# A change to a kernel

A Trainium2 kernel in Tile. Each change is traced through the code before it is run; then its result is given, and at the end why.

## The reference

~~~python
import jax, jax.numpy as jnp
from jax import lax
import numpy as np
D_MODEL = 2048
BATCH = 1
SEQ = 256
DEPTH = 1
CHUNK = 64
Q_BLOCK = 128
N_BRANCH = 3
D_RNN = D_MODEL // 2
N_RNN_BLOCKS = 8
RNN_BLOCK = D_RNN // N_RNN_BLOCKS
CONV_WIDTH = 4
LRU_C = 8.0
N_HEADS = 8
HEAD_DIM = 128
D_ATTN = N_HEADS * HEAD_DIM
D_POOL = D_MODEL // 2
POOL_WINDOWS = (2, 4, 8, 16)
N_POOL_GROUPS = 4
POOL_GROUP = D_POOL // N_POOL_GROUPS
D_FF = ((-(-8 * D_MODEL // 3) + 255) // 256) * 256
NORM_EPS = 1e-6
IN_SIZES = (D_RNN, D_RNN, D_ATTN, D_ATTN, D_ATTN, N_HEADS, D_POOL, N_BRANCH * D_MODEL)
D_IN = D_RNN * 2 + D_ATTN * 3 + N_HEADS + D_POOL + N_BRANCH * D_MODEL
kernel_name = "hybrid_rglru_fox_pool_block"
def rms_norm(x, g):
    xf = x.astype(jnp.float32)
    y = xf * lax.rsqrt(jnp.mean(xf * xf, axis=-1, keepdims=True) + NORM_EPS)
    return (y * g.astype(jnp.float32)).astype(x.dtype)
def split_columns(p):
    offsets = []
    acc = 0
    for s in IN_SIZES[:-1]:
        acc += s
        offsets.append(acc)
    return jnp.split(p, offsets, axis=-1)
def causal_depthwise_conv(u, w, b):
    S = u.shape[1]
    up = jnp.pad(u, ((0, 0), (CONV_WIDTH - 1, 0), (0, 0)))
    out = b + up[:, 0:S] * w[0]
    for k in range(1, CONV_WIDTH):
        out = out + up[:, k:k + S] * w[k]
    return out
def rg_lru(u, w_r, b_r, w_i, b_i, lam):
    B, S, _ = u.shape
    ub = u.reshape(B, S, N_RNN_BLOCKS, RNN_BLOCK)
    r = jax.nn.sigmoid(jnp.einsum('bsnc,ncd->bsnd', ub, w_r).reshape(B, S, D_RNN) + b_r)
    i = jax.nn.sigmoid(jnp.einsum('bsnc,ncd->bsnd', ub, w_i).reshape(B, S, D_RNN) + b_i)
    log_a = (LRU_C * r.astype(jnp.float32)) * jax.nn.log_sigmoid(lam.astype(jnp.float32))
    a = jnp.exp(log_a)
    b_in = jnp.sqrt(-jnp.expm1(2.0 * log_a)) * (i * u).astype(jnp.float32)
    def combine(left, right):
        a1, b1 = left
        a2, b2 = right
        return a1 * a2, a2 * b1 + b2
    _, h = lax.associative_scan(combine, (a, b_in), axis=1)
    return h.astype(u.dtype)
def forgetting_attention(q, k, v, f_logit):
    B, S, H, Dh = q.shape
    nb = S // Q_BLOCK
    scale = Dh ** -0.5
    F = jnp.cumsum(jax.nn.log_sigmoid(f_logit.astype(jnp.float32)), axis=1).transpose(0, 2, 1)
    k_h = k.transpose(0, 2, 1, 3)
    v_h = v.transpose(0, 2, 1, 3)
    q_blocks = q.reshape(B, nb, Q_BLOCK, H, Dh).transpose(1, 0, 3, 2, 4)
    F_blocks = F.reshape(B, H, nb, Q_BLOCK).transpose(2, 0, 1, 3)
    k_pos = jnp.arange(S)
    def one_block(args):
        qb, Fq, blk = args
        s = jnp.einsum('bhqd,bhkd->bhqk', qb, k_h, preferred_element_type=jnp.float32) * scale
        s = s + Fq[..., None] - F[:, :, None, :]
        q_pos = blk * Q_BLOCK + jnp.arange(Q_BLOCK)
        s = jnp.where(q_pos[:, None] >= k_pos[None, :], s, -jnp.inf)
        p = jax.nn.softmax(s, axis=-1)
        return jnp.einsum('bhqk,bhkd->bhqd', p.astype(v_h.dtype), v_h)
    o = lax.map(one_block, (q_blocks, F_blocks, jnp.arange(nb)))
    return o.transpose(1, 0, 3, 2, 4).reshape(B, S, H * Dh)
def multiscale_pool(u, w_pool, scale):
    B, S, _ = u.shape
    uf = u.astype(jnp.float32).reshape(B, S, N_POOL_GROUPS, POOL_GROUP)
    cs = jnp.cumsum(uf, axis=1)
    t = jnp.arange(1, S + 1, dtype=jnp.float32)
    outs = []
    for g, w in enumerate(POOL_WINDOWS):
        c = cs[:, :, g]
        lagged = jnp.pad(c, ((0, 0), (w, 0), (0, 0)))[:, :S]
        cnt = jnp.minimum(t, w)[None, :, None]
        outs.append((c - lagged) / cnt - uf[:, :, g])
    pooled = jnp.stack(outs, axis=2).astype(u.dtype)
    y = jnp.einsum('bsgc,gcd->bsgd', pooled, w_pool).reshape(B, S, D_POOL)
    return y * scale
def hybrid_layer(x, g_mix, w_in, b_forget, conv_w, conv_b, w_rg, b_rg, w_ig, b_ig, lru_lambda,
                 w_pool, pool_scale, w_branch_rnn, w_branch_attn, w_branch_pool, w_out,
                 g_ffn, w_ffn_in, w_ffn_out):
    B, S, _ = x.shape
    h = rms_norm(x, g_mix)
    rnn_x, rnn_y, q, k, v, f_logit, pool_in, gate_logits = split_columns(h @ w_in)
    u = causal_depthwise_conv(rnn_x, conv_w, conv_b)
    y_a = jax.nn.gelu(rnn_y) * rg_lru(u, w_rg, b_rg, w_ig, b_ig, lru_lambda)
    y_b = forgetting_attention(q.reshape(B, S, N_HEADS, HEAD_DIM),
                               k.reshape(B, S, N_HEADS, HEAD_DIM),
                               v.reshape(B, S, N_HEADS, HEAD_DIM),
                               f_logit + b_forget)
    y_c = multiscale_pool(pool_in, w_pool, pool_scale)
    gates = jax.nn.sigmoid(gate_logits.astype(jnp.float32)).astype(x.dtype).reshape(B, S, N_BRANCH, D_MODEL)
    merged = (gates[:, :, 0] * (y_a @ w_branch_rnn)
              + gates[:, :, 1] * (y_b @ w_branch_attn)
              + gates[:, :, 2] * (y_c @ w_branch_pool))
    x = x + merged @ w_out
    h2 = rms_norm(x, g_ffn)
    gate, up = jnp.split(h2 @ w_ffn_in, 2, axis=-1)
    return x + (jax.nn.silu(gate) * up) @ w_ffn_out
def setup_inputs(seed: int = 0) -> dict:
    key = jax.random.key(seed)
    ks = jax.random.split(key, 24)
    f32 = jnp.float32
    nrm = lambda k, shape, s: jax.random.normal(k, shape, f32) * s
    a8 = jax.random.uniform(ks[10], (DEPTH, D_RNN), f32, 0.9, 0.999)
    a = a8 ** (1.0 / LRU_C)
    lru_lambda = jnp.log(a) - jnp.log1p(-a)
    return {
        "x": jax.random.normal(ks[0], (BATCH, SEQ, D_MODEL), f32),
        "g_mix": 1.0 + nrm(ks[1], (DEPTH, D_MODEL), 0.05),
        "w_in": nrm(ks[2], (DEPTH, D_MODEL, D_IN), D_MODEL ** -0.5),
        "b_forget": jax.random.uniform(ks[3], (DEPTH, N_HEADS), f32, 1.0, 4.0),
        "conv_w": nrm(ks[4], (DEPTH, CONV_WIDTH, D_RNN), CONV_WIDTH ** -0.5),
        "conv_b": nrm(ks[5], (DEPTH, D_RNN), 0.02),
        "w_rg": nrm(ks[6], (DEPTH, N_RNN_BLOCKS, RNN_BLOCK, RNN_BLOCK), RNN_BLOCK ** -0.5),
        "b_rg": nrm(ks[7], (DEPTH, D_RNN), 0.02),
        "w_ig": nrm(ks[8], (DEPTH, N_RNN_BLOCKS, RNN_BLOCK, RNN_BLOCK), RNN_BLOCK ** -0.5),
        "b_ig": nrm(ks[9], (DEPTH, D_RNN), 0.02),
        "lru_lambda": lru_lambda,
        "w_pool": nrm(ks[11], (DEPTH, N_POOL_GROUPS, POOL_GROUP, POOL_GROUP), POOL_GROUP ** -0.5),
        "pool_scale": 1.0 + nrm(ks[12], (DEPTH, D_POOL), 0.1),
        "w_branch_rnn": nrm(ks[13], (DEPTH, D_RNN, D_MODEL), D_RNN ** -0.5),
        "w_branch_attn": nrm(ks[14], (DEPTH, D_ATTN, D_MODEL), D_ATTN ** -0.5),
        "w_branch_pool": nrm(ks[15], (DEPTH, D_POOL, D_MODEL), D_POOL ** -0.5),
        "w_out": nrm(ks[16], (DEPTH, D_MODEL, D_MODEL), D_MODEL ** -0.5),
        "g_ffn": 1.0 + nrm(ks[17], (DEPTH, D_MODEL), 0.05),
        "w_ffn_in": nrm(ks[18], (DEPTH, D_MODEL, 2 * D_FF), D_MODEL ** -0.5),
        "w_ffn_out": nrm(ks[19], (DEPTH, D_FF, D_MODEL), D_FF ** -0.5),
        "g_final": 1.0 + nrm(ks[20], (D_MODEL,), 0.05),
    }
def reference(x, g_mix, w_in, b_forget, conv_w, conv_b, w_rg, b_rg, w_ig, b_ig, lru_lambda,
              w_pool, pool_scale, w_branch_rnn, w_branch_attn, w_branch_pool, w_out,
              g_ffn, w_ffn_in, w_ffn_out, g_final):
    for l in range(DEPTH):
        x = hybrid_layer(x, g_mix[l], w_in[l], b_forget[l], conv_w[l], conv_b[l], w_rg[l], b_rg[l],
                         w_ig[l], b_ig[l], lru_lambda[l], w_pool[l], pool_scale[l],
                         w_branch_rnn[l], w_branch_attn[l], w_branch_pool[l], w_out[l],
                         g_ffn[l], w_ffn_in[l], w_ffn_out[l])
    return rms_norm(x, g_final)
_drawn_inputs = setup_inputs
def setup_inputs(seed=0):
    import zlib
    import numpy as np
    out = dict(_drawn_inputs(seed))
    spreads = {}
    factors = {'b_rg': 63.911, 'b_ig': 40.289}
    for name, (base, spread) in spreads.items():
        noise = np.random.default_rng([zlib.crc32(name.encode()), seed]).standard_normal(out[name].shape)
        drawn = base * np.exp(spread * noise) if base else spread * noise
        out[name] = __import__('jax').numpy.asarray(drawn.astype(out[name].dtype))
    for name, factor in factors.items():
        out[name] = (out[name] * factor).astype(out[name].dtype)
    return out
~~~

## The kernel

This version passes the check below. Lines that stand in the diff are not repeated here, as marked.

~~~python
from contextlib import ExitStack
import concourse.bass as bass
import concourse.tile as tile
from concourse import mybir
from concourse._compat import with_exitstack
F32 = mybir.dt.float32
# ... lines 7 to 13 stand in the diff
KD = D // P
DB = 1024
KB = DB // P
H = 8
FF = 5632
NF = FF // P
EPS = 1e-6
WIN = (2, 4, 8, 16)
PADW = 16
# ... lines 23 to 28 stand in the diff
def block_kernel(ctx: ExitStack, tc: tile.TileContext, xT, vec,
                 wvf, wqk, wxy, wpi, wgate, wri, wpool, wbr, wout, wffi, wffo, out):
    nc = tc.nc
    V, S, G, PE = nc.vector, nc.scalar, nc.gpsimd, nc.tensor
    const = ctx.enter_context(tc.tile_pool(name="const", bufs=1))
    raw_p = ctx.enter_context(tc.tile_pool(name="raw", bufs=3))
    hl_p = ctx.enter_context(tc.tile_pool(name="hl", bufs=4))
    acc_p = ctx.enter_context(tc.tile_pool(name="acc", bufs=4, space=bass.MemoryType.PSUM))
    aux_p = ctx.enter_context(tc.tile_pool(name="aux", bufs=4, space=bass.MemoryType.PSUM))
    hT_p = ctx.enter_context(tc.tile_pool(name="hT", bufs=1))
    sm = ctx.enter_context(tc.tile_pool(name="sm", bufs=2))
    def acc():
        return acc_p.tile([P, 512], F32, name="acc")
    def aux(dt=F32):
        return aux_p.tile([P, 512], dt, name="aux")
    def load(src, n):
        r = raw_p.tile([P, RAW], F32, name="raw")
        nc.sync.dma_start(r[:, :n], src)
        return r
# ... lines 48 to 55 stand in the diff
        return [split(r, i * n, n) for i in range(parts)]
    def mm_t(ps, hi, lo, rhs, nk, first, last):
        for k in range(nk):
            w = slice(k * P, (k + 1) * P)
# ... lines 60 to 120 stand in the diff
    def log_sigmoid(dst, z, n, nm):
        ab = const.tile([P, n], F32, name=nm + "ab")
        w = const.tile([P, n], F32, name=nm + "w")
        a = const.tile([P, n], F32, name=nm + "a")
        V.scalar_tensor_tensor(ab, z, -1.0, z, ALU.mult, ALU.max)
        S.activation(ab, ab, AF.Exp, scale=-1.0)
        V.tensor_scalar_add(w, ab, 2.0)
        V.reciprocal(w, w)
        V.tensor_mul(ab, ab, w)
        V.tensor_mul(w, ab, ab)
        V.tensor_scalar_mul(a, w, 1.0 / 17.0)
        for c in (15, 13, 11, 9, 7, 5, 3):
            V.scalar_tensor_tensor(a, a, 1.0 / c, w, ALU.add, ALU.mult)
# ... lines 134 to 182 stand in the diff
    G.affine_select(out=ident_f, in_=ident_f, compare_op=ALU.not_equal, fill=1.0, base=0,
                    pattern=[[-1, P]], channel_multiplier=1)
    G.tensor_copy(ident, ident_f)
    mask = at_p.tile([P, 3 * P], F32, name="mask", bufs=1)
    G.memset(mask, 0.0)
    for c in (0, 2):
        G.affine_select(out=mask[:, c * P:(c + 1) * P], in_=mask[:, c * P:(c + 1) * P],
                        compare_op=ALU.is_ge, fill=MASKED, base=0, pattern=[[-1, P]],
                        channel_multiplier=1)
    tri = at_p.tile([P, 2, T], F32, name="tri", bufs=1)
    G.memset(tri, 1.0)
# ... lines 194 to 211 stand in the diff
        return hl
    off = (0, P)
    def scores(h, q, k):
        sc = aux()
        for t in range(2):
            n = (t + 1) * P
            o = sc[:, off[t]:off[t] + n]
            tq = slice(t * P, (t + 1) * P)
            tl = slice(T + t * P, T + (t + 1) * P)
# ... lines 221 to 228 stand in the diff
        pl = at_p.tile([P, 3 * P], F32R, name="pl")
        for t in range(2):
            c = slice(off[t], off[t] + (t + 1) * P)
            V.tensor_tensor_reduce(out=ns[:, c], in0=sc[:, c], in1=mask[:, c], scale=-1.0,
                                   scalar=3e38, op0=ALU.add, op1=ALU.min, accum_out=st[:, t:t + 1])
            S.activation(ns[:, c], ns[:, c], AF.Exp, bias=st[:, t:t + 1], scale=-1.0,
                         accum_out=st[:, 2 + t:3 + t])
        V.reciprocal(st[:, 4:6], st[:, 2:4])
        for t in range(2):
            c = slice(off[t], off[t] + (t + 1) * P)
            S.activation(ph[:, c], ns[:, c], AF.Copy, scale=st[:, 4 + t:5 + t])
            V.scalar_tensor_tensor(pl[:, c], ns[:, c], st[:, 4 + t:5 + t], ph[:, c].bitcast(F32),
                                   ALU.mult, ALU.subtract)
        return ph, pl
    def transposed(ph, pl):
        pT = []
        for nm, src in (("pTh", ph), ("pTl", pl)):
            tp = aux(F32R)
            for d in range(3):
                PE.transpose(tp[:, d * P:(d + 1) * P], src[:, d * P:(d + 1) * P], ident)
            dst = at_p.tile([P, 3 * P], F32R, name=nm)
            if nm == "pTh":
                S.copy(dst, tp[:, :3 * P].bitcast(F32))
            else:
                V.tensor_copy(dst, tp[:, :3 * P].bitcast(F32))
            pT.append(dst)
        return pT
    def values(h, pT):
        po = aux()
        hc = slice(h * P, (h + 1) * P)
        for t in range(2):
            o = po[:, t * P:T]
            c = slice(2 * t * P, (2 * t + 2 - t) * P)
            PE.matmul(o, lhsT=vhl[:, t, 0, hc], rhs=pT[0][:, c], start=t == 0, stop=False)
            PE.matmul(o, lhsT=vhl[:, t, 0, hc], rhs=pT[1][:, c], start=False, stop=False)
# ... lines 264 to 285 stand in the diff
        if prev is not None:
            values(h - 1, prev)
        p = scores(h, q, k)
        nk = qk_proj(h + 1, 1) if h + 1 < H else None
        prev = transposed(*p)
        q, k = nq, nk
    values(H - 1, prev)
    at_p.release()
    yAC_p = tc.alloc_tile_pool(name="yAC", bufs=1)
    yA = yAC_p.tile([P, KB, 2 * T], F32R, name="yA")
    yC = yAC_p.tile([P, KB, 2 * T], F32R, name="yC")
    sg_p = tc.alloc_tile_pool(name="sig", bufs=9)
    mx_p = tc.alloc_tile_pool(name="mix", bufs=1)
    def lru_in(g):
        px = mx_p.tile([P, 2, PADW + T], F32, name="px")
        py = mx_p.tile([P, 2, T], F32, name="py")
        G.memset(px[:, :, :PADW], 0.0)
        for s, dst in ((0, px[:, :, PADW:]), (1, py)):
# ... lines 304 to 316 stand in the diff
                                               ALU.mult, ALU.add)
                uh = mx_p.tile([P, 2, T], F32R, name="uh")
                ul = mx_p.tile([P, 2, T], F32R, name="ul")
# ... lines 320 to 327 stand in the diff
        return u, uh, ul, ga
    def lru_out(g, u, uh, ul, ga):
        rg = mx_p.tile([P, 2, PADW + T], F32, name="rg")[:, :, :T]
        ig = mx_p.tile([P, 2, PADW + T], F32, name="ig")[:, :, :T]
        (hi, lo), = pieces(wri[g], 512, 1)
        for b in range(2):
            n = 2 * g + b
            ps = aux()
            for s in range(2):
                o = ps[:, s * T:(s + 1) * T]
                w = slice((2 * s + b) * P, (2 * s + b + 1) * P)
                PE.matmul(o, lhsT=hi[:, w], rhs=uh[:, b, :], start=True, stop=False)
                PE.matmul(o, lhsT=hi[:, w], rhs=ul[:, b, :], start=False, stop=False)
# ... lines 341 to 355 stand in the diff
        V.tensor_mul(rc, rc, ig)
        for b in range(2):
            V.tensor_tensor_scan(rg[:, b, :], av[:, b, :], rc[:, b, :], 0.0, ALU.mult, ALU.add)
        V.scalar_tensor_tensor(rg, rg, 0.5, ga, ALU.mult, ALU.mult)
        cs = slice(2 * g, 2 * g + 2)
        S.copy(yA[:, cs, :T], rg)
        V.tensor_sub(yA[:, cs, T:], rg, yA[:, cs, :T].bitcast(F32))
    inv = const.tile([P, 4, PADW], F32, name="inv")
    for g, w in enumerate(WIN):
        G.memset(inv[:, g, :], 1.0 / w)
        for t in range(w - 1):
            G.memset(inv[:, g, t:t + 1], 1.0 / (t + 1))
    def pool_in(g):
        w = WIN[g]
        pin = mx_p.tile([P, 2, PADW + T], F32, name="pin")
        G.memset(pin[:, :, :PADW], 0.0)
# ... lines 372 to 378 stand in the diff
            G.tensor_add(nxt[:, :, first:], cur[:, :, first:], cur[:, :, first - sh:PADW + T - sh])
            cur, sh = nxt, sh * 2
            first += sh
        for b in range(2):
            G.tensor_mul(cur[:, b, PADW:2 * PADW], cur[:, b, PADW:2 * PADW], inv[:, g, :])
        V.tensor_sub(cur[:, :, PADW:2 * PADW], cur[:, :, PADW:2 * PADW], pin[:, :, PADW:2 * PADW])
        V.scalar_tensor_tensor(cur[:, :, 2 * PADW:], cur[:, :, 2 * PADW:], 1.0 / w,
                               pin[:, :, 2 * PADW:], ALU.mult, ALU.subtract)
        mh = mx_p.tile([P, 2, T], F32R, name="uh")
        ml = mx_p.tile([P, 2, T], F32R, name="ul")
        S.copy(mh, cur[:, :, PADW:])
        V.tensor_sub(ml, cur[:, :, PADW:], mh.bitcast(F32))
        return mh, ml
    def pool_out(g, mh, ml):
        (hi, lo), = pieces(wpool[g], 512, 1)
        ps = aux()
        for d in range(2):
            o = ps[:, d * T:(d + 1) * T]
            for c in range(2):
                w_ = slice(c * T + d * P, c * T + (d + 1) * P)
                PE.matmul(o, lhsT=hi[:, w_], rhs=mh[:, c, :], start=c == 0, stop=False)
                PE.matmul(o, lhsT=hi[:, w_], rhs=ml[:, c, :], start=False, stop=False)
                PE.matmul(o, lhsT=lo[:, w_], rhs=mh[:, c, :], start=False, stop=c == 1)
        for d in range(2):
            n = 2 * g + d
            o = ps[:, d * T:(d + 1) * T]
            sc_ = vecs[:, PS + n:PS + n + 1]
# ... lines 406 to 411 stand in the diff
        if g:
            pool_out(g - 1, *pool)
# ... lines 414 to 437 stand in the diff
        for b, y in enumerate((yB, yC, yA)):
            hi, lo = split(r3, b * 1024, 1024) if b < 2 else split(r1, 0, 1024)
            ps = acc()
# ... lines 441 to 453 stand in the diff
            S.square(sacc, xt[:, 0, :])
        else:
# ... lines 456 to 479 stand in the diff
    yB_p.release()
    ac_p = tc.alloc_tile_pool(name="act", bufs=1)
    act = ac_p.tile([P, NF, 2 * T], F32R, name="act")
# ... lines 483 to 488 stand in the diff
        V.tensor_mul(gt, gt, R2)
        S.activation(gt, gt, AF.Silu)
        evac_t(pu, up)
        G.tensor_mul(up, up, R2)
        V.tensor_mul(gt, gt, up)
# ... lines 494 to 499 stand in the diff
            n = min(16, NF - a)
            r = load(wffo[m, :, a * P:(a + n) * P], n * P)
            for c in range(0, n, 8):
# ... lines 503 to 519 stand in the diff
    return w.reshape(k, P, n, P).transpose(2, 1, 0, 3).reshape(n, P, k * P)
def kernel(**inputs):
    import numpy as np
    import concourse.bacc as _bacc
    from concourse.bass_utils import run_bass_kernel_spmd as _run
    a = {k: np.asarray(v) for k, v in inputs.items()}
    x = a["x"].reshape(T, D)
    w = a["w_in"].reshape(D, -1)
    def cols(name):
        return a[name].reshape(-1, P).T
    def pair(p, q):
        s = np.stack([p, q], axis=1)
        return s.reshape(-1, *s.shape[2:])
    vec = np.concatenate([
        cols("g_mix"), cols("g_ffn"), cols("conv_w"), cols("conv_b"), cols("b_rg"), cols("b_ig"),
        cols("lru_lambda"), cols("pool_scale"),
        np.broadcast_to(a["b_forget"].reshape(1, H), (P, H)), cols("g_final")], axis=1)
    V0, F0, G0 = 4 * DB, 5 * DB, 6 * DB + H
    wvf = w[:, V0:F0 + H].reshape(8, 2, P, 3 * VB).transpose(0, 2, 1, 3).reshape(8, P, RAW)
    sec = [_blocks(w[:, i * DB:(i + 1) * DB], KD) for i in range(4)]
    gate = [_blocks(w[:, G0 + i * D:G0 + (i + 1) * D], KD) for i in range(3)]
    rg = np.stack([a["w_rg"].reshape(8, P, P), a["w_ig"].reshape(8, P, P)])
    up = _blocks(a["w_ffn_in"].reshape(D, 2 * FF), KD)
    lay = {
        "xT": x.T.reshape(KD, P, T).transpose(1, 0, 2),
        "vec": vec,
        "wvf": wvf,
        "wqk": pair(sec[2], sec[3]),
        "wxy": pair(sec[0], sec[1]),
        "wpi": _blocks(w[:, F0 + H:G0], KD),
        "wgate": np.stack([gate[1], gate[2], gate[0]], axis=1).reshape(-1, P, D),
        "wri": rg.reshape(2, 4, 2, P, P).transpose(1, 3, 0, 2, 4).reshape(4, P, 512),
        "wpool": a["w_pool"].reshape(4, 2, P, T).transpose(0, 2, 1, 3).reshape(4, P, 512),
        "wbr": np.concatenate([_blocks(a[f"w_branch_{n}"].reshape(DB, D), KB)
                               for n in ("attn", "pool", "rnn")], axis=2),
        "wout": _blocks(a["w_out"].reshape(D, D), KD),
        "wffi": pair(up[:NF], up[NF:]),
        "wffo": _blocks(a["w_ffn_out"].reshape(FF, D), NF),
    }
    nc = _bacc.Bacc("TRN2", target_bir_lowering=False, num_devices=1)
    arrays, args = {}, []
    for name, v in lay.items():
        v = np.ascontiguousarray(v)
        arrays[f"in_{name}"] = v
        args.append(nc.dram_tensor(f"in_{name}", v.shape, mybir.dt.from_np(v.dtype),
                                   kind="ExternalInput").ap())
    args.append(nc.dram_tensor("out_0", (P, KD, T), F32, kind="ExternalOutput").ap())
    with tile.TileContext(nc) as tc:
        block_kernel(tc, *args)
    r = _run(nc, [arrays], core_ids=[0])
    got = r.results[0]["out_0"]
    return np.ascontiguousarray(got.transpose(2, 1, 0).reshape(1, T, D))
~~~

## The check

Each version is built for the chip and then run in the instruction-level simulator with its race detector on. The run must end, and the outputs must be finite and agree with the reference within bounds. A version can fail by a data race, a semaphore race, a deadlock, NaN or inf, wrong values, a read of memory that it has not written, or a refusal by the build. The simulator fills memory that was never written with NaN and refuses most reads of bytes that still belong to an earlier tile. Tile gives a tile its slot at its first write; tiles of one tag take their slots in the order in which the code first writes them, while other ready work may be reordered; a deadlock over slots is found when the kernel is built.

## Change 1, to the kernel above

~~~diff
--- before.py
+++ after.py
@@ -7,7 +7,6 @@
 F32R = mybir.dt.float32r
 AF = mybir.ActivationFunctionType
 ALU = mybir.AluOpType
-AX = mybir.AxisListType
 P = 128
 T = 256
 D = 2048
@@ -23,6 +22,10 @@
 VB = 344
 RAW = 2 * 3 * VB
 MASKED = -1e30
+KNORM = 10
+GATES = (2, 2, 2, 4)
+WARM = 8
+AHEAD = 200
 GM, GF, CW, CB, BR, BI, LM, PS, BF, GL = 0, 16, 32, 64, 72, 80, 88, 96, 104, 112
 NV = 128
 @with_exitstack
@@ -48,8 +51,9 @@
     def split(r, a, n):
         hi = hl_p.tile([P, RAW // 2], F32R, name="whi")
         lo = hl_p.tile([P, RAW // 2], F32R, name="wlo")
-        S.copy(hi[:, :n], r[:, a:a + n])
-        V.tensor_sub(lo[:, :n], r[:, a:a + n], hi[:, :n].bitcast(F32))
+        with tc.high_priority(offset=AHEAD):
+            S.copy(hi[:, :n], r[:, a:a + n])
+            V.tensor_sub(lo[:, :n], r[:, a:a + n], hi[:, :n].bitcast(F32))
         return hi, lo
     def pieces(src, n, parts):
         r = load(src, parts * n)
@@ -60,61 +64,69 @@
             PE.matmul(ps, lhsT=hi[:, w], rhs=rhs(k), start=first and k == 0, stop=False)
             PE.matmul(ps[:, :T], lhsT=lo[:, w], rhs=rhs(k)[:, :T], start=False,
                       stop=last and k == nk - 1)
-    def evac_t(ps, dst):
+    def mm_n(ps, hi, lo, rhs, nk, first, last):
+        for k in range(nk):
+            w = slice(k * P, (k + 1) * P)
+            o = ps[:, :T]
+            PE.matmul(o, lhsT=hi[:, w], rhs=rhs(k)[:, :T], start=first and k == 0, stop=False)
+            PE.matmul(o, lhsT=hi[:, w], rhs=rhs(k)[:, T:], start=False, stop=False)
+            PE.matmul(o, lhsT=lo[:, w], rhs=rhs(k)[:, :T], start=False, stop=last and k == nk - 1)
+    def evac_t(ps, dst, scale=1.0):
         tmp = sm.tile([P, T], F32, name="evt")
-        S.copy(tmp, ps[:, T:])
-        V.tensor_add(dst, ps[:, :T], tmp)
-    def proj_t(src, rhs):
-        ps = acc()
+        with tc.high_priority(offset=AHEAD):
+            if scale == 1.0:
+                S.copy(tmp, ps[:, T:])
+                V.tensor_add(dst, ps[:, :T], tmp)
+            else:
+                S.activation(tmp, ps[:, T:], AF.Copy, scale=scale)
+                V.scalar_tensor_tensor(dst, ps[:, :T], scale, tmp, ALU.mult, ALU.add)
+    def proj_t(src, rhs, bank=None):
+        ps = acc() if bank is None else bank
         for i, (hi, lo) in enumerate(pieces(src, 1024, 2)):
             mm_t(ps, hi, lo, lambda k, i=i: rhs(i * 8 + k), 8, i == 0, i == 1)
         return ps
     hT = hT_p.tile([P, KD, 2 * T], F32R, name="hT")
     vecs = const.tile([P, NV], F32, name="vecs")
-    Rq = const.tile([P, T], F32, name="Rq")
     x_p = ctx.enter_context(tc.tile_pool(name="x", bufs=1))
     xt = x_p.tile([P, KD, T], F32, name="xt")
     yB_p = tc.alloc_tile_pool(name="yB", bufs=1)
     yB = yB_p.tile([P, KB, 2 * T], F32R, name="yB")
+    at_p = tc.alloc_tile_pool(name="attn", bufs=2)
+    vhl = at_p.tile([P, 2, 2, DB], F32R, name="vhl", bufs=1)
     st_p = tc.alloc_tile_pool(name="start", bufs=1)
-    S.dma_start(vecs, vec)
+    nc.sync.dma_start(vecs, vec)
     ones = const.tile([P, P], F32, name="ones")
     G.memset(ones, 1.0)
-    part = st_p.tile([P, 2, T], F32, name="part")
-    wv = {}
-    def load_v(k):
-        wv[k] = raw_p.tile([P, RAW], F32, name="raw")
-        for c in range(2):
-            nc.sync.dma_start(wv[k][:, c * RAW // 2:(c + 1) * RAW // 2],
-                              wvf[k // 2, :, c * RAW // 2:(c + 1) * RAW // 2])
-    for k in range(0, KD, 2):
-        ks = slice(k, k + 2)
-        S.dma_start(xt[:, ks, :], xT[:, ks, :])
-        if k < 6:
-            load_v(k)
-        xg = st_p.tile([P, 2, T], F32, name="xg", bufs=2)
-        for c in range(2):
-            V.tensor_scalar_mul(xg[:, c, :], xt[:, k + c, :], vecs[:, GM + k + c:GM + k + c + 1])
-        S.copy(hT[:, ks, :T], xg)
-        V.tensor_sub(hT[:, ks, T:], xg, hT[:, ks, :T].bitcast(F32))
-        if k == 0:
-            G.tensor_mul(part, xt[:, ks, :], xt[:, ks, :])
-        else:
-            sq = st_p.tile([P, 2, T], F32, name="sq", bufs=2)
-            G.tensor_mul(sq, xt[:, ks, :], xt[:, ks, :])
+    part = st_p.tile([P, T], F32, name="part")
+    warm = aux()
+    for _ in range(WARM):
+        PE.matmul(warm[:, :P], lhsT=ones, rhs=ones, start=True, stop=True)
+    def prepare_x(k):
+        g_ = vecs[:, GM + k:GM + k + 1]
+        with tc.high_priority(offset=AHEAD):
+            S.activation(hT[:, k, :T], xt[:, k, :], AF.Copy, scale=g_)
+            V.scalar_tensor_tensor(hT[:, k, T:], xt[:, k, :], g_, hT[:, k, :T].bitcast(F32),
+                                   ALU.mult, ALU.subtract)
+        sq = part
+        if k:
+            sq = st_p.tile([P, T], F32, name="sq", bufs=2)
+        S.square(sq, xt[:, k, :])
+        if k:
             G.tensor_add(part, part, sq)
-    ssum = st_p.tile([P, T], F32, name="ssum")
-    G.tensor_add(ssum, part[:, 0, :], part[:, 1, :])
     def rsqrt_mean(dst, ss, n, pool, nm):
         ms = pool.tile([P, n], F32, name=nm[0])
         rt = pool.tile([P, n], F32, name=nm[1])
         r0 = pool.tile([P, n], F32, name="nr", bufs=1)
-        V.tensor_scalar(ms, ss, 1.0 / D, EPS, ALU.mult, ALU.add)
+        for i, part in enumerate(ss):
+            w = n // len(ss)
+            V.tensor_scalar(ms[:, i * w:(i + 1) * w], part, 1.0 / D, EPS, ALU.mult, ALU.add)
         S.sqrt(rt, ms)
         V.reciprocal(r0, rt)
         V.tensor_mul(rt, r0, r0)
         V.tensor_mul(rt, rt, ms)
         V.tensor_scalar(rt, rt, -0.5, 1.5, ALU.mult, ALU.add)
+        if dst is None:
+            return r0, rt
         V.tensor_mul(dst, r0, rt)
     def rhs_h(k):
         return hT[:, k, :]
@@ -134,49 +146,6 @@
         V.scalar_tensor_tensor(a, a, 1.0, ab, ALU.add, ALU.mult)
         V.tensor_scalar_min(w, z, 0.0)
         V.scalar_tensor_tensor(dst, a, -2.0, w, ALU.mult, ALU.add)
-    ps = [[(acc if j < 2 else aux)() for _ in range(2)] for j in range(3)]
-    for k in range(0, KD, 2):
-        if k not in wv:
-            load_v(k)
-        r = wv.pop(k)
-        for c in range(2):
-            hi, lo = split(r, c * RAW // 2, RAW // 2)
-            for j in range(3):
-                w = slice(j * VB, (j + 1) * VB)
-                for t in range(2):
-                    xh = hT[:, k + c, t * P:(t + 1) * P]
-                    xl = hT[:, k + c, T + t * P:T + (t + 1) * P]
-                    o = ps[j][t][:, :VB]
-                    PE.matmul(o, lhsT=xh, rhs=hi[:, w], start=k + c == 0, stop=False)
-                    PE.matmul(o, lhsT=xh, rhs=lo[:, w], start=False, stop=False)
-                    PE.matmul(o, lhsT=xl, rhs=hi[:, w], start=False, stop=k + c == KD - 1)
-    pss = aux()
-    PE.matmul(pss[:, :T], lhsT=ones, rhs=ssum, start=True, stop=True)
-    for t in range(2):
-        PE.matmul(pss[:, T + t:T + t + 1], lhsT=ssum[:, t * P:(t + 1) * P], rhs=ones[:, :1],
-                  start=True, stop=True)
-    Rall = const.tile([P, T + 2], F32, name="Rall")
-    rsqrt_mean(Rall, pss[:, :T + 2], T + 2, st_p, ("r1ms", "r1rt"))
-    Rrow = Rall[:, :T]
-    rcol = Rall[:, T:]
-    V.tensor_scalar_mul(Rq, Rrow, float(P) ** -0.5)
-    st_p.release()
-    s2 = const.tile([P, KB], F32, name="s2")
-    log_sigmoid(s2, vecs[:, LM:LM + KB], KB, "lm")
-    V.tensor_scalar_mul(s2, s2, -4.0)
-    at_p = tc.alloc_tile_pool(name="attn", bufs=2)
-    vhl = at_p.tile([P, 2, 2, DB], F32R, name="vhl", bufs=1)
-    fl = const.tile([P, 2, H], F32, name="fl")
-    for j in range(3):
-        n = VB if j < 2 else DB - 2 * VB
-        for t in range(2):
-            cs = slice(j * VB, j * VB + n)
-            S.activation(vhl[:, t, 0, cs], ps[j][t][:, :n], AF.Copy, scale=rcol[:, t:t + 1])
-            V.scalar_tensor_tensor(vhl[:, t, 1, cs], ps[j][t][:, :n], rcol[:, t:t + 1],
-                                   vhl[:, t, 0, cs].bitcast(F32), ALU.mult, ALU.subtract)
-            if j == 2:
-                V.scalar_tensor_tensor(fl[:, t, :], ps[j][t][:, n:n + H], rcol[:, t:t + 1],
-                                       vecs[:, BF:BF + H], ALU.mult, ALU.add)
     ident_f = at_p.tile([P, P], F32, name="ident_f", bufs=1)
     ident = const.tile([P, P], F32R, name="ident")
     G.memset(ident_f, 0.0)
@@ -194,18 +163,86 @@
     for t in range(2):
         G.affine_select(out=tri[:, t, :], in_=tri[:, t, :], compare_op=ALU.is_ge, fill=0.0,
                         base=-t * P, pattern=[[1, T]], channel_multiplier=-1)
-    sel = at_p.tile([P, H, T], F32R, name="sel", bufs=1)
-    nsel = at_p.tile([P, H, P], F32R, name="nsel", bufs=1)
-    for o, v in ((sel, 1.0), (nsel, -1.0)):
+    LF = at_p.tile([P, H, T], F32R, name="LF", bufs=1)
+    RF = at_p.tile([P, H, T], F32R, name="RF", bufs=1)
+    for o, v, first in ((LF, -1.0, 64), (RF, 1.0, 0)):
         G.memset(o.bitcast(F32), 0.0)
-        for base in (0, -32):
+        for base in (-first, -first - 32):
             G.affine_select(out=o, in_=o, compare_op=ALU.not_equal, fill=v, base=base,
-                            pattern=[[-1, H], [0, o.shape[2]]], channel_multiplier=1)
-    def qk_proj(h, s):
-        ps = proj_t(wqk[2 * h + s], rhs_h)
+                            pattern=[[-1, H], [0, T]], channel_multiplier=1)
+    ps = [[(acc if j < 2 else aux)() for _ in range(2)] for j in range(3)]
+    rcol = const.tile([P, 2], F32, name="rcol")
+    def stats():
+        pss = aux()
+        PE.matmul(pss[:, :T], lhsT=ones, rhs=part, start=True, stop=True)
+        for t in range(2):
+            PE.matmul(pss[:, T + t:T + t + 1], lhsT=part[:, t * P:(t + 1) * P], rhs=ones[:, :1],
+                      start=True, stop=True)
+        Rall = st_p.tile([P, T + 2], F32, name="Rall")
+        rsqrt_mean(Rall, [pss[:, :T + 2]], T + 2, st_p, ("r1ms", "r1rt"))
+        G.tensor_copy(rcol, Rall[:, T:])
+        return Rall[:, :T]
+    def normalise(k):
+        g_ = vecs[:, GM + k:GM + k + 1]
+        xn = st_p.tile([P, T], F32, name="xn", bufs=2)
+        G.tensor_mul(xn, xt[:, k, :], Rrow)
+        S.activation(hT[:, k, :T], xn, AF.Copy, scale=g_)
+        V.scalar_tensor_tensor(hT[:, k, T:], xn, g_, hT[:, k, :T].bitcast(F32), ALU.mult, ALU.subtract)
+    W3 = 3 * VB
+    loaded = normal = 0
+    for k in range(0, KD, 2):
+        r = raw_p.tile([P, RAW], F32, name="raw")
+        for c in range(2):
+            ahead = k + c if k < 2 else min(KD - 1, 2 * k + c)
+            new = range(loaded, ahead + 1)
+            for kx in new:
+                nc.sync.dma_start(xt[:, kx, :], xT[:, kx, :])
+            loaded = max(loaded, ahead + 1)
+            step = W3 if k + c else VB
+            for a in range(c * W3, (c + 1) * W3, step):
+                nc.sync.dma_start(r[:, a:a + step], wvf[k // 2, :, a:a + step])
+            for kx in new:
+                prepare_x(kx)
+        if k == KNORM:
+            Rrow = stats()
+        for c in range(2):
+            step = W3 if k + c else VB
+            for a in range(0, W3, step):
+                hi, lo = split(r, c * W3 + a, step)
+                for j in range(a // VB, (a + step) // VB):
+                    w = slice(j * VB - a, (j + 1) * VB - a)
+                    for t in range(2):
+                        xh = hT[:, k + c, t * P:(t + 1) * P]
+                        xl = hT[:, k + c, T + t * P:T + (t + 1) * P]
+                        o = ps[j][t][:, :VB]
+                        PE.matmul(o, lhsT=xh, rhs=hi[:, w], start=k + c == 0, stop=False)
+                        PE.matmul(o, lhsT=xh, rhs=lo[:, w], start=False, stop=False)
+                        PE.matmul(o, lhsT=xl, rhs=hi[:, w], start=False, stop=k + c == KD - 1)
+        if k >= KNORM:
+            for kx in range(normal, min(normal + 4, k + 2) if k < KD - 2 else KD):
+                normalise(kx)
+                normal = kx + 1
+    psq = proj_t(wqk[0], rhs_h, aux())
+    st_p.release()
+    s2 = const.tile([P, KB], F32, name="s2")
+    log_sigmoid(s2, vecs[:, LM:LM + KB], KB, "lm")
+    V.tensor_scalar_mul(s2, s2, -4.0)
+    fl = const.tile([P, 2, H], F32, name="fl")
+    for j in range(3):
+        n = VB if j < 2 else DB - 2 * VB
+        for t in range(2):
+            cs = slice(j * VB, j * VB + n)
+            S.activation(vhl[:, t, 0, cs], ps[j][t][:, :n], AF.Copy, scale=rcol[:, t:t + 1])
+            V.scalar_tensor_tensor(vhl[:, t, 1, cs], ps[j][t][:, :n], rcol[:, t:t + 1],
+                                   vhl[:, t, 0, cs].bitcast(F32), ALU.mult, ALU.subtract)
+            if j == 2:
+                V.scalar_tensor_tensor(fl[:, t, :], ps[j][t][:, n:n + H], rcol[:, t:t + 1],
+                                       vecs[:, BF:BF + H], ALU.mult, ALU.add)
+    def qk_proj(h, s, ps=None):
+        if ps is None:
+            ps = proj_t(wqk[2 * h + s], rhs_h)
         a = at_p.tile([P, T], F32, name="qka")
-        evac_t(ps, a)
-        V.tensor_mul(a, a, Rrow if s else Rq)
+        evac_t(ps, a, 1.0 if s else float(P) ** -0.5)
         hl = at_p.tile([P, 2 * T], F32R, name=f"qk{s}")
         S.copy(hl[:, :T], a)
         V.tensor_sub(hl[:, T:], a, hl[:, :T].bitcast(F32))
@@ -221,8 +258,7 @@
             PE.matmul(o, lhsT=q[:, tq], rhs=k[:, :n], start=True, stop=False)
             PE.matmul(o, lhsT=q[:, tq], rhs=k[:, T:T + n], start=False, stop=False)
             PE.matmul(o, lhsT=q[:, tl], rhs=k[:, :n], start=False, stop=False)
-            PE.matmul(o, lhsT=FT[:, tq], rhs=sel[:, h, :n], start=False, stop=False)
-            PE.matmul(o, lhsT=nsel[:, h, :], rhs=FT[:, :n], start=False, stop=True)
+            PE.matmul(o, lhsT=LF[:, h, tq], rhs=RF[:, h, :n], start=False, stop=True)
         ns = at_p.tile([P, 3 * P], F32, name="ns")
         st = at_p.tile([P, 8], F32, name="st")
         ph = at_p.tile([P, 3 * P], F32R, name="ph")
@@ -264,22 +300,22 @@
             PE.matmul(o, lhsT=vhl[:, t, 1, hc], rhs=pT[0][:, c], start=False, stop=t == 1)
         S.copy(yB[:, h, :T], po[:, :T])
         V.tensor_sub(yB[:, h, T:], po[:, :T], yB[:, h, :T].bitcast(F32))
-    q, k = qk_proj(0, 0), qk_proj(0, 1)
+    q, k = qk_proj(0, 0, psq), qk_proj(0, 1)
     ls = at_p.tile([P, 2, P], F32, name="ls", bufs=1)
     G.memset(ls, 0.0)
     lsv = const.tile([P, 2, H], F32, name="lsv")
     log_sigmoid(lsv.rearrange("p a b -> p (a b)"), fl.rearrange("p a b -> p (a b)"), 2 * H, "fg")
-    V.tensor_copy(ls[:, :, 0:H], lsv)
-    V.tensor_copy(ls[:, :, 32:32 + H], lsv)
+    for c in range(0, P, 32):
+        G.tensor_copy(ls[:, :, c:c + H], lsv)
     psf = aux()
     for t in range(2):
         PE.matmul(psf[:, :T], lhsT=ls[:, t, :], rhs=tri[:, t, :], start=t == 0, stop=t == 1)
-    FT = at_p.tile([P, T], F32R, name="FT", bufs=1)
-    G.memset(FT.bitcast(F32), 0.0)
-    FTt = at_p.tile([P, T], F32R, name="FTt", bufs=1)
-    S.copy(FT[0:H, :], psf[0:H, :T])
-    S.copy(FTt[32:32 + H, :], psf[32:32 + H, :T])
-    V.tensor_sub(FT[32:32 + H, :], psf[32:32 + H, :T], FTt[32:32 + H, :].bitcast(F32))
+    FT = at_p.tile([P, 1, T], F32R, name="FT", bufs=1)
+    S.copy(FT[:, 0, :], psf[:, :T])
+    for c in (32, 96):
+        V.tensor_sub(FT[c:c + 32, 0, :], psf[c:c + 32, :T], FT[c:c + 32, 0, :].bitcast(F32))
+    S.copy(LF[0:64], FT[0:64].bitcast(F32).broadcast_to([64, H, T]))
+    S.copy(RF[64:P], FT[64:P].bitcast(F32).broadcast_to([64, H, T]))
     prev = None
     for h in range(H):
         nq = qk_proj(h + 1, 0) if h + 1 < H else None
@@ -304,13 +340,13 @@
             for b in range(2):
                 ps = proj_t(wxy[2 * (2 * g + b) + s], rhs_h)
                 evac_t(ps, dst[:, b, :])
-                V.tensor_mul(dst[:, b, :], dst[:, b, :], Rrow)
             if s == 0:
                 u = mx_p.tile([P, 2, T], F32, name="u")
                 for b in range(2):
                     n = 2 * g + b
-                    V.tensor_scalar(u[:, b, :], px[:, b, PADW:], vecs[:, CW + 24 + n:CW + 25 + n],
-                                    vecs[:, CB + n:CB + n + 1], ALU.mult, ALU.add)
+                    S.activation(u[:, b, :], px[:, b, PADW:], AF.Identity,
+                                 scale=vecs[:, CW + 24 + n:CW + 25 + n],
+                                 bias=vecs[:, CB + n:CB + n + 1])
                     for w in range(3):
                         V.scalar_tensor_tensor(u[:, b, :], px[:, b, PADW - 3 + w:PADW - 3 + w + T],
                                                vecs[:, CW + w * 8 + n:CW + w * 8 + n + 1], u[:, b, :],
@@ -320,8 +356,8 @@
                 S.copy(uh, u)
                 V.tensor_sub(ul, u, uh.bitcast(F32))
         ga = mx_p.tile([P, 2, T], F32, name="ga")
-        G.tensor_mul(ga, py, py)
-        G.tensor_scalar(ga, ga, 0.044715, 1.0, ALU.mult, ALU.add)
+        S.square(ga, py)
+        S.activation(ga, ga, AF.Copy, scale=0.044715, bias=1.0)
         G.tensor_mul(ga, ga, py)
         S.activation(ga, ga, AF.Tanh, scale=0.7978845608028654)
         V.scalar_tensor_tensor(ga, ga, 1.0, py, ALU.add, ALU.mult)
@@ -341,15 +377,15 @@
                 PE.matmul(o, lhsT=lo[:, w], rhs=uh[:, b, :], start=False, stop=True)
             S.activation(rg[:, b, :], ps[:, :T], AF.Sigmoid, bias=vecs[:, BR + n:BR + n + 1])
             S.activation(ig[:, b, :], ps[:, T:], AF.Sigmoid, bias=vecs[:, BI + n:BI + n + 1])
+        rc = mx_p.tile([P, 2, T], F32, name="rc")
+        av = mx_p.tile([P, 2, T], F32, name="av")
         for b in range(2):
             n = 2 * g + b
             S.activation(rg[:, b, :], rg[:, b, :], AF.Tanh, scale=s2[:, n:n + 1])
-        rc = mx_p.tile([P, 2, T], F32, name="rc")
-        av = mx_p.tile([P, 2, T], F32, name="av")
-        V.tensor_scalar_add(rc, rg, 1.0)
-        V.reciprocal(rc, rc)
+            S.activation(rc[:, b, :], rg[:, b, :], AF.Copy, bias=1.0)
+            V.reciprocal(rc[:, b, :], rc[:, b, :])
         V.scalar_tensor_tensor(rg, rg, 2.0, rc, ALU.mult, ALU.mult)
-        V.tensor_scalar(av, rg, -1.0, 1.0, ALU.mult, ALU.add)
+        S.activation(av, rg, AF.Copy, scale=-1.0, bias=1.0)
         V.scalar_tensor_tensor(rc, av, 1.0, rg, ALU.add, ALU.mult)
         S.sqrt(rc, rc)
         G.tensor_mul(ig, ig, u)
@@ -372,7 +408,6 @@
         for b in range(2):
             ps = proj_t(wpi[2 * g + b], rhs_h)
             evac_t(ps, pin[:, b, PADW:])
-            V.tensor_mul(pin[:, b, PADW:], pin[:, b, PADW:], Rrow)
         cur, sh, first = pin, 1, 1
         while sh < w:
             nxt = mx_p.tile([P, 2, PADW + T], F32, name="lev0" if sh in (1, 4) else "lev1")
@@ -406,6 +441,13 @@
             S.activation(yC[:, n, :T], o, AF.Copy, scale=sc_)
             V.scalar_tensor_tensor(yC[:, n, T:], o, sc_, yC[:, n, :T].bitcast(F32), ALU.mult,
                                    ALU.subtract)
+    def gate(n):
+        ps = proj_t(wgate[n], rhs_h)
+        a = sg_p.tile([P, T], F32, name="sig")
+        evac_t(ps, a)
+        S.activation(a, a, AF.Sigmoid)
+        sigs[n] = a
+    sigs = {}
     lru = pool = None
     for g in range(4):
         got = lru_in(g)
@@ -414,24 +456,14 @@
         lru = got
         pool = pool_in(g)
         lru_out(g, *lru)
-    def gates(m):
-        got = []
-        for b in range(3):
-            ps = proj_t(wgate[3 * m + b], rhs_h)
-            a = sg_p.tile([P, T], F32, name="sig")
-            evac_t(ps, a)
-            G.tensor_mul(a, a, Rrow)
-            S.activation(a, a, AF.Sigmoid)
-            got.append(a)
-        return got
-    ahead = {0: gates(0)}
-    pool_out(3, *pool)
-    ahead[1] = gates(1)
+        for i in range(GATES[g]):
+            gate(len(sigs))
+            if g == 3 and i == 1:
+                pool_out(3, *pool)
     mx_p.release()
     mT_p = tc.alloc_tile_pool(name="mT", bufs=1)
     mT = mT_p.tile([P, KD, 2 * T], F32R, name="mT")
     for m in range(KD):
-        sg = ahead.pop(m)
         r3 = load(wbr[m, :, 0:2048], 2048)
         r1 = load(wbr[m, :, 2048:3072], 1024)
         tot = sm.tile([P, T], F32, name="t0")
@@ -441,13 +473,16 @@
             mm_t(ps, hi, lo, lambda k, y=y: y[:, k, :], KB, True, True)
             o = tot if b == 0 else sm.tile([P, T], F32, name="t1")
             evac_t(ps, o)
-            V.tensor_mul(o, o, sg[b])
-            if b:
-                G.tensor_add(tot, tot, o)
-        S.copy(mT[:, m, :T], tot)
-        V.tensor_sub(mT[:, m, T:], tot, mT[:, m, :T].bitcast(F32))
-        if m + 2 < KD:
-            ahead[m + 2] = gates(m + 2)
+            with tc.high_priority(offset=AHEAD):
+                V.tensor_mul(o, o, sigs[3 * m + b])
+                if b:
+                    (G if b == 1 else V).tensor_add(tot, tot, o)
+        with tc.high_priority(offset=AHEAD):
+            S.copy(mT[:, m, :T], tot)
+            V.tensor_sub(mT[:, m, T:], tot, mT[:, m, :T].bitcast(F32))
+        for _ in range(3):
+            if len(sigs) < 3 * KD:
+                gate(len(sigs))
     h2 = hT_p.tile([P, KD, 2 * T], F32R, name="hT")
     def squares(m, sacc):
         if m == 0:
@@ -456,24 +491,18 @@
             sq = sm.tile([P, T], F32, name="t1")
             S.square(sq, xt[:, m, :])
             G.tensor_add(sacc, sacc, sq)
-    def row_rstd(sacc, nm):
-        ps = aux()
-        PE.matmul(ps[:, :T], lhsT=ones, rhs=sacc, start=True, stop=True)
-        R = Rq if nm == "n2" else Rall[:, :T]
-        rsqrt_mean(R, ps[:, :T], T, sm, ("t0", "t1"))
-        return R
     s2acc = const.tile([P, T], F32, name="sacc")
     for m in range(KD):
         ps = proj_t(wout[m], lambda k: mT[:, k, :])
         o = sm.tile([P, T], F32, name="t0")
         evac_t(ps, o)
-        V.tensor_add(xt[:, m, :], xt[:, m, :], o)
         g_ = vecs[:, GF + m:GF + m + 1]
-        S.activation(h2[:, m, :T], xt[:, m, :], AF.Copy, scale=g_)
-        V.scalar_tensor_tensor(h2[:, m, T:], xt[:, m, :], g_, h2[:, m, :T].bitcast(F32), ALU.mult,
-                               ALU.subtract)
+        with tc.high_priority(offset=AHEAD):
+            V.tensor_add(xt[:, m, :], xt[:, m, :], o)
+            S.activation(h2[:, m, :T], xt[:, m, :], AF.Copy, scale=g_)
+            V.scalar_tensor_tensor(h2[:, m, T:], xt[:, m, :], g_, h2[:, m, :T].bitcast(F32),
+                                   ALU.mult, ALU.subtract)
         squares(m, s2acc)
-    R2 = row_rstd(s2acc, "n2")
     mT_p.release()
     sg_p.release()
     yAC_p.release()
@@ -483,6 +512,11 @@
     for f in range(NF):
         pg = proj_t(wffi[2 * f], lambda k: h2[:, k, :])
         pu = proj_t(wffi[2 * f + 1], lambda k: h2[:, k, :])
+        if f == 0:
+            ps = aux()
+            PE.matmul(ps[:, :T], lhsT=ones, rhs=s2acc, start=True, stop=True)
+            R2 = const.tile([P, T], F32, name="R2")
+            rsqrt_mean(R2, [ps[:, :T]], T, sm, ("t0", "t1"))
         gt = sm.tile([P, T], F32, name="t0")
         up = sm.tile([P, T], F32, name="t1")
         evac_t(pg, gt)
@@ -494,6 +528,8 @@
         S.copy(act[:, f, :T], gt)
         V.tensor_sub(act[:, f, T:], gt, act[:, f, :T].bitcast(F32))
     s3acc = const.tile([P, T], F32, name="sacc")
+    rcol3 = const.tile([P, 2], F32, name="rcol3")
+    last = KD - 1
     for m in range(KD):
         ps = acc()
         for a in range(0, NF, 16):
@@ -503,17 +539,43 @@
                 nk = min(8, n - c)
                 hi, lo = split(r, c * P, nk * P)
                 k0 = a + c
-                mm_t(ps, hi, lo, lambda k, k0=k0: act[:, k0 + k, :], nk, k0 == 0, k0 + nk == NF)
-        o = sm.tile([P, T], F32, name="t0")
-        evac_t(ps, o)
-        V.tensor_add(xt[:, m, :], xt[:, m, :], o)
-        squares(m, s3acc)
-        S.activation(xt[:, m, :], xt[:, m, :], AF.Copy, scale=vecs[:, GL + m:GL + m + 1])
-    R3 = row_rstd(s3acc, "n3")
+                if m == last and k0 == 32:
+                    pss = [aux()[:, :1] for _ in range(2)]
+                    for t in range(2):
+                        PE.matmul(pss[t], lhsT=s3acc[:, t * P:(t + 1) * P], rhs=ones[:, :1],
+                                  start=True, stop=False)
+                (mm_n if m == last else mm_t)(ps, hi, lo, lambda k, k0=k0: act[:, k0 + k, :], nk,
+                                              k0 == 0, k0 + nk == NF)
+        g_ = vecs[:, GL + m:GL + m + 1]
+        if m < last:
+            o = sm.tile([P, T], F32, name="t0")
+            evac_t(ps, o)
+            V.tensor_add(xt[:, m, :], xt[:, m, :], o)
+            squares(m, s3acc)
+            S.activation(xt[:, m, :], xt[:, m, :], AF.Copy, scale=g_)
+            if m == last // 2:
+                S.sqrt(rcol3, s3acc[:, :2])
+        else:
+            V.tensor_add(xt[:, m, :], xt[:, m, :], ps[:, :T])
+            sq = sm.tile([P, T], F32, name="t1")
+            S.square(sq, xt[:, m, :])
+            S.activation(xt[:, m, :], xt[:, m, :], AF.Copy, scale=g_)
+    for t in range(2):
+        tq = slice(t * P, (t + 1) * P)
+        PE.matmul(pss[t], lhsT=sq[:, tq], rhs=ones[:, :1], start=False, stop=True)
+    f0, f1 = rsqrt_mean(None, pss, 2, const, ("r3ms", "r3rt"))
+    diag = sm.tile([P, T], F32, name="t0")
+    R3 = aux()
+    for t in range(2):
+        tq = slice(t * P, (t + 1) * P)
+        V.tensor_scalar(diag[:, tq], ident.bitcast(F32), f0[:, t:t + 1], f1[:, t:t + 1], ALU.mult,
+                        ALU.mult)
+        PE.matmul(R3[:, tq], lhsT=ones, rhs=diag[:, tq], start=True, stop=True)
     for m in range(KD):
-        (V if m % 3 != 2 else G).tensor_mul(xt[:, m, :], xt[:, m, :], R3)
-        if m % 4 == 3:
-            nc.sync.dma_start(out[:, m - 3:m + 1, :], xt[:, m - 3:m + 1, :])
+        V.tensor_mul(xt[:, m, :], xt[:, m, :], R3[:, :T])
+        first = {0: 0, last: last}.get(m, m - 1)
+        if m % 2 == 0 or m == last:
+            (nc.sync if m % 4 else S).dma_start(out[:, first:m + 1, :], xt[:, first:m + 1, :])
     ac_p.release()
 def _blocks(w, k):
     n = w.shape[1] // P
~~~

### Trace

1. Diff in order.
- Constants KNORM, GATES, WARM and AHEAD are added; AX goes.
- `split` and `evac_t` get high priority, and `evac_t` gets a scale; `mm_n` is new; `proj_t` can take a bank.
- The start is rebuilt: `at_p` now opens below `st_p`, warm matmuls are added, and `prepare_x`, `stats` and `normalise` appear. `rsqrt_mean` takes a list.
- `sel`/`nsel` become `LF`/`RF`, and `FT` is rebuilt.
- Multiplications by Rrow after projections go.
- LRU arithmetic moves to ScalarE.
- Gates go through `sigs` (tag "sig", 9 slots).
- R2 is computed at f == 0.
- The tail uses split statistics in two aux banks, a diagonal, and new output slices.

2. Loads. `ahead` gives xt 0, then 1; k=2: 2..4, then 5; k=4: 6..8, 9; k=6: 10..12, 13; k=8: 14, 15. Each `hT[:, k+c]` is prepared before its matmuls. All sixteen squares are in `part` before `stats()` at k=10. The `part` loop name inside `rsqrt_mean` is local there, so `stats` still sees the tile.

3. Does `normalise` destroy operands still needed raw? At k=10 it takes kx 0..3, at k=12 4..7, at k=14 8..15, each after the V matmuls on those kx are written in the code. Tile tracks the write after read. `xn = xt*Rrow`, then g, split into hi and lo: every later projection gets the full norm. V was made from raw x*g and is scaled by `rcol`, as is `fl`. The removed Rrow factors are therefore accounted for. q takes 128^-0.5 in `evac_t`, k takes 1.0.

4. First split: at k+c=0 step is 344, a = 0, 344, 688, j = 0, 1, 2 and w = 0:344. Afterwards step is 1032 and w is j*344. Six banks each get one start at k+c=0 and one stop at 15.

5. PSUM tags. acc: four V banks. aux: warm, two V banks, pss, then psq takes warm's slot, which nobody reads. The k projection needs an acc bank, freed by the vhl evacuation written before it. psf follows with aux slots freed likewise. No cycle. Single matmuls into pss columns T and T+1 clear written-bits only, and the Trainium skill's PSUM page says the data stays.

6. Space at the start, in bytes per partition. raw 24768, hl 33024, hT 32768, xt 16384, yB 16384, sm 7168: 130496. const: ones, vecs, ident 1536; small tiles 480; inv 256; sacc and R2 2048; tail tiles 128: 4448. at: vhl 16384, ident_f/mask/tri 4096, LF/RF 16384, qka 2048, qk0/qk1 8192, ns/ph/pl/pTh/pTl 15360, st 64, ls/FT 2048: 64576. start: part 1024, sq 2048, xn 2048, four of 1056: 9344. Total 208864 against about 208 KiB (224 less 16 KiB). Mix: 134944 + 32768 + 9216 + 32768 = 209696. FFN: 134944 - 16384 + 90112 = 208672. All fit.

7. Forget term. `LF` has -1 at partitions 64+h and 96+h; `RF` has 1 at h and 32+h. `ls` copies columns at 0, 32, 64, 96, so psf holds F in four groups. FT is rounded everywhere, then groups 32 and 96 become residues. `LF[0:64]` and `RF[64:P]` are overwritten with FT broadcast over heads. The product is (Fhi+Flo)[q] from the low half and -(Fhi+Flo)[k] from the high half. It is the old pair of matmuls in one, with a true stop. Partition starts 32, 64 and 96 are aligned; unused rows are zero by `G.memset(ls, 0.0)`, so nothing unwritten is read.

8. LRU moves: `Identity` with scale and bias pointers gives the conv's last tap and its bias. `Copy` with 1.0 bias gives 1+tanh; scale -1, bias 1 gives 1-rg. `func(scale*in+bias)` matches each old expression. `rc` and `av` are created before use.

9. Gates: 2+2+2+4 = 10 tiles before m=0, with 9 slots. Is this a slot deadlock? Gate 9's add into `a` waits for sigs[0], whose last reader is `V.tensor_mul(o, o, sigs[3 * m + b])` at m=0, b=0, later in the code. Gate 9 meanwhile holds one acc bank of four and one evt slot of two. The m=0, b=0 work needs a raw slot (freed by splits), hl slots, another acc bank, the other evt slot and t0: none belongs to the stuck gate, nor does it read sigs[9]. First writes of the same tag keep code order while other ready work may be reordered, so this ready work goes ahead, the mul runs, and slot 0 frees.

10. Middle trip: after m=0, sigs 3..9 remain and 10, 11, 12 are asked for; 10 and 11 fit, 12 waits for sig 3, read at m=1, b=0, which again needs nothing of gate 12. At m=12 the indices are 46 and 47, ending at 48. Need at m is 3m+2, below 10+3m. The mx_p space is also independent: pool_out(3) precedes gates 8 and 9. The suspicion closes.

11. R2 is written at f=0 before `V.tensor_mul(gt, gt, R2)`; its t0/t1 temporaries precede gt and up. s3acc reuses tag sacc after the R2 matmul, the last reader of s2acc.

12. Tail. k0 takes 0, 8, ..., 32, 40. At m=15, k0=32, two aux banks open with s3acc covering m 0..14. The final matmuls with `sq` of m=15 use start=False in separate banks, whose bits nobody else clears. `mm_n` sums hi·hi, hi·lo and lo·hi into `ps[:, :T]`, started at k0=0, stopped at 43, so its single read is complete.

13. `rsqrt_mean(None, pss, 2, ...)` has w=1 and fills both ms columns. diag = ident*r0*rt; ones.T @ diag repeats each token's factor on all partitions, equal to Newton's product. `ident` is in const and survives `at_p.release()`. Each VectorE instruction there reads at most one PSUM tensor. Output slices: 0, 1-2, 3-4, ..., 13-14, 15, complete. `S.sqrt(rcol3, ...)` reads positive sums and nobody reads rcol3.

14. Weighing: no fault was met. The riskiest new access is gate 9's write into a tenth sig tile, closed by the mul on sigs[0] being reachable without it. Next come the tight space and the in-place hT rewrite, both closed. No printed line of this version uses `AX`. The forecast is a pass.

Verdict before the run: it passes the check (chance of passing: 83 in 100).

### Result

The version passed the check.

## Why change 1 passed

A near version gave wrong values:

~~~text
output 0 (1, 256, 2048): relative error 5.500e-02 (under 2e-2 is asked for); farthest at (0, 120, 598): -1.9491021633148193 for -1.6735644340515137
~~~

From that version to this one:

~~~diff
--- before.py
+++ after.py
@@ -8,5 +8,4 @@
 AF = mybir.ActivationFunctionType
 ALU = mybir.AluOpType
-AX = mybir.AxisListType
 P = 128
 T = 256
@@ -24,5 +23,5 @@
 RAW = 2 * 3 * VB
 MASKED = -1e30
-KNORM = 6
+KNORM = 10
 GATES = (2, 2, 2, 4)
 WARM = 8
~~~

The result rests on when `Rrow = stats()` reads `part`. `ahead = k + c if k < 2 else min(KD - 1, 2 * k + c)` loads blocks up to 1, 5, 9, 13 and 15 at k = 0, 2, 4, 6 and 8. Each `prepare_x` adds one block's squares. With `KNORM = 10` the test `if k == KNORM:` runs after all sixteen, and the matmuls with `ones` give the full sum.

The near version has `KNORM = 6`. There `stats()` runs after blocks 0 to 13, so the squares of 14 and 15 are missing, while `rsqrt_mean` still multiplies by `1.0 / D`. Tile orders the later adds after the read, so nothing races. For blocks of like size the mean falls by one eighth, and the factor rises by about 6.9 percent in both `Rrow` and `rcol`. That fits the finite output with relative error 5.500e-02 in the message. The only other differing line, unused `AX`, appears in no printed use.

The rule comes from the code: Tile orders accesses but does not make a sum complete. The second risk, ten gates for nine "sig" slots, is closed because the read of `sigs[0]` does not need gate 9.

On a chip. No chip run of this version is shown, and a pass in the simulator leaves that open.

The trace in hindsight. The forecast was right. Step 2 decided it: its load counts recount correctly, and it puts "All sixteen squares" before `stats()` at k=10. It did not say that k=6 would be too early. Step 6 is false in its label "Mix: 134944 + 32768 + 9216 + 32768": the last 32768 belongs to `mT`, and the printed `mx_p` tiles come to 27392 bytes, so the mix stage printed is 204320; 209696 is the later stage with `mT`. The verdict is unaffected. The space totals rest on printed lines. The result settles that the slots build, the space suffices and no line needs `AX`.

To carry over. When a running sum is read at a tunable loop trip while loads run ahead, list the blocks accumulated by that trip and compare them with the divisor. Tracked dependencies keep an early read race-free but leave the sum partial.
